# A change to a kernel

A Trainium2 kernel in raw Bass. Each change is traced through the code before it is run; then its result is given, and at the end why.

## The inputs

From the reference program:

~~~python
D_MODEL = 2048
BATCH = 1
SEQ = 128
DEPTH = 2
DEC_BATCH = 1
DEC_SEQ = 128
PAST_LEN = 128
GRID_W = 64
N_MIXERS = 2
N_HEADS = 16
HEAD_DIM = D_MODEL // N_HEADS
NA_ROWS_MAX = 8
NA_COLS = 16
RPB_R = 2 * NA_ROWS_MAX - 1
RPB_C = 2 * NA_COLS - 1
S5_CH = 16
S5_GROUPS = D_MODEL // S5_CH
S5_P = 64
Q_BLOCK = 128
EPS = 1e-6
DT_MIN = 0.001
DT_MAX = 0.1
kernel_name = "hybrid_na_s5_prefix_denoise_step"
_drawn_inputs = setup_inputs
def setup_inputs(seed: int = 0) -> dict:
    key = jax.random.key(seed)
    ks = jax.random.split(key, 32)
    f32 = jnp.float32
    d = D_MODEL
    sd = d ** -0.5
    def nrm(k, shape, s=1.0):
        return jax.random.normal(k, shape, f32) * s
    n_idx = jnp.arange(S5_P, dtype=f32)
    return {
        "x_prompt": nrm(ks[0], (BATCH, SEQ, d)),
        "x_sample": nrm(ks[1], (DEC_BATCH, DEC_SEQ, d)),
        "cache_l0_k": nrm(ks[2], (DEC_BATCH, PAST_LEN, N_HEADS, HEAD_DIM)),
        "cache_l0_v": nrm(ks[3], (DEC_BATCH, PAST_LEN, N_HEADS, HEAD_DIM)),
        "state_l1_s5": nrm(ks[4], (DEC_BATCH, 2, 2, S5_GROUPS, S5_P), 0.5),
        "c": nrm(ks[5], (DEC_BATCH, d)),
        "c_ctx": nrm(ks[6], (d,)),
        "l0_norm_g": 1.0 + nrm(ks[7], (d,), 0.1),
        "l0_w_ada": nrm(ks[8], (d, 3 * d), 0.5 * sd),
        "l0_b_ada": nrm(ks[9], (3 * d,), 0.01),
        "l0_w_in": nrm(ks[10], (d, 4 * d), sd),
        "l0_rpb": nrm(ks[11], (N_HEADS, RPB_R, RPB_C), 0.1),
        "l0_w_out": nrm(ks[12], (d, d), sd),
        "l1_norm_g": 1.0 + nrm(ks[13], (d,), 0.1),
        "l1_w_ada": nrm(ks[14], (d, 3 * d), 0.5 * sd),
        "l1_b_ada": nrm(ks[15], (3 * d,), 0.01),
        "l1_w_in": nrm(ks[16], (d, 2 * d), sd),
        "l1_a_re": -0.5 + nrm(ks[17], (2, S5_GROUPS, S5_P), 0.01),
        "l1_a_im": jnp.pi * n_idx + nrm(ks[18], (2, S5_GROUPS, S5_P), 0.01),
        "l1_log_dt": jax.random.uniform(ks[19], (2, S5_GROUPS), f32,
                                        minval=math.log(DT_MIN), maxval=math.log(DT_MAX)),
        "l1_b_re": nrm(ks[20], (2, S5_GROUPS, S5_P, S5_CH), (2.0 * S5_CH) ** -0.5),
        "l1_b_im": nrm(ks[21], (2, S5_GROUPS, S5_P, S5_CH), (2.0 * S5_CH) ** -0.5),
        "l1_c_re": nrm(ks[22], (2, S5_GROUPS, S5_CH, S5_P), (2.0 * S5_P) ** -0.5),
        "l1_c_im": nrm(ks[23], (2, S5_GROUPS, S5_CH, S5_P), (2.0 * S5_P) ** -0.5),
        "l1_d": nrm(ks[24], (d,)),
        "l1_w_glu": nrm(ks[25], (d, d), sd),
        "l1_b_glu": nrm(ks[26], (d,), 0.01),
        "l1_w_out": nrm(ks[27], (d, d), sd),
        "final_norm_g": 1.0 + nrm(ks[28], (d,), 0.1),
    }
def setup_inputs(seed=0):
    import zlib
    import numpy as np
    out = dict(_drawn_inputs(seed))
    spreads = {}
    factors = {'cache_l0_k': 2.937,
     'l0_b_ada': 4.257,
     'l0_rpb': 64.0,
     'l1_b_ada': 3.047,
     'l1_a_re': 20.615,
     'l1_b_glu': 64.0,
     'l1_c_re': 3.219,
     'l1_c_im': 3.234}
    for name, (base, spread) in spreads.items():
        noise = np.random.default_rng([zlib.crc32(name.encode()), seed]).standard_normal(out[name].shape)
        drawn = base * np.exp(spread * noise) if base else spread * noise
        out[name] = __import__('jax').numpy.asarray(drawn.astype(out[name].dtype))
    for name, factor in factors.items():
        out[name] = (out[name] * factor).astype(out[name].dtype)
    return out
~~~

## The kernel

This version passes the check below. Parts that the changes do not touch are left out, as marked.

~~~python
import math
from contextlib import ExitStack
import concourse.bass as bass
from concourse import mybir
import numpy as np
F32 = mybir.dt.float32
F32R = mybir.dt.float32r
ALU = mybir.AluOpType
ACT = mybir.ActivationFunctionType
AX = mybir.AxisListType.X
P = 128
D = 2048
KT = D // P
NS = 2
BN = 512
CK = 4
NCK = KT // CK
# ... lines 18 to 21 left out
GRID_W, NA_COLS, NA_ROWS = 64, 16, 8
NEG = -1e30
S5G, S5P, S5C = 128, 64, 16
CH = 4
NCH = P // CH
M2 = NS * NCH
NW = 4
NR = 16
GW = 2 * NR
NDL = 2 * CH - 1
NQ = 4 * NW
GQ = 2 * NR // 4
B_IN0, B_OUT0, B_IN1, B_GLU, B_OUT1, B_END = 0, 16, 20, 28, 32, 36
A_EARLY = 8
UB = 2 * NCK
NU = B_END * UB
AHEAD = 3
TG = KT // 2
STAGES = (B_IN0, B_OUT0, B_IN1, B_GLU, B_OUT1)
def table_units(n):
    if n < 12:
        steps = ((1, 3, 4, 7, 8), (11, 14, 15, 17, 18), (18, 21, 22, 27, 28))[n % 3] if n else (4, 6, 7, 9, 10)
        return tuple(UB * 4 * (n // 3) + u for u in steps)
    steps = ((2, 5, 6, 8, 9), (9, 11, 12, 14, 15), (16, 18, 19, 21, 22), (23, 25, 26, 28, 29))[n - 12]
# ... lines 46 to 49 left out
def ada_beside(b):
    if 0 <= b < 12:
        return 8 + b
# ... lines 53 to 74 stand in the diff
    return sum(1 + is_gate(ada_beside(x)) for x in range(b) if ada_beside(x) is not None)
def fin_bank(b):
    return 4 if b == B_IN1 else 7
def ada_order(b):
    return sum(ada_beside(x) is not None for x in range(b))
def build(nc, d):
    with ExitStack() as ctx:
        K = 1024
        def at(name, shape, off, dt=F32):
            return nc.alloc_sbuf_tensor_at(name, shape, dt, offset=16512 + off)
        def sem(name):
            return ctx.enter_context(nc.semaphore(name))
# ... lines 87 to 90 left out
        xhi = at("xhi", [P, KT, NS, P], 80 * K, F32R)
# ... lines 92 to 100 stand in the diff
        bT = at("bT", [P, 24, 4], m + 6 * K + 64)
# ... lines 102 to 110 left out
        ar = 176 * K
# ... lines 112 to 126 left out
        par = at("par", [P, 4, GQ, S5C], 62 * K)
        bs = at("bs", [P, 2, 4, P], m + 2 * K)
        apw = at("apw", [P, 2, CH + 1, S5G], ar + 20 * K + 256)
# ... lines 130 to 132 left out
        pw = at("pw", [P, 2, 2, CH, GQ], ar + 30 * K + 768)
        dm = at("dm", [P, 4, 2, S5C], ar + 31 * K + 256)
        tmp = at("tmp", [P, 18, S5G], 128 * K)
# ... lines 136 to 154 stand in the diff
        ps = ctx.enter_context(nc.psum_tensor("ps", [P, 8, BN], F32))
        band_d = nc.dram_tensor("band_scratch", (NW, 4, 4, 2, S5C, NDL * S5C), F32).ap()
        bt_d = nc.dram_tensor("btab_scratch", (NW, P, NR * 2 * P), F32).ap()
        ct_d = nc.dram_tensor("ctab_scratch", (NW, P, 4, 2 * CH * GQ * S5C), F32).ap()
        u_d = nc.dram_tensor("u_scratch", (NS * P, D), F32).ap()
# ... lines 160 to 166 stand in the diff
        s_ada0, s_ada1 = sem("ada_early_used"), sem("ada_used")
        s_cz, s_cond, s_adasb = sem("cond_zero"), sem("cond_ready"), sem("ada_sb")
        s_adaE, s_adaEout = sem("ada_early_fin"), sem("ada_early_out")
        s_adafin, s_adaout, s_bg = sem("ada_fin"), sem("ada_out"), sem("bgate_in")
# ... lines 171 to 177 stand in the diff
        s_ctout, s_dm, s_f = sem("c_stored"), sem("skip_in"), sem("s5_factors")
        s_band, s_bandsb, s_bandd, s_bandout = sem("band_pe"), sem("band_sb"), sem("band_d"), sem("band_stored")
        s_attin, s_kvout = sem("att_in"), sem("kv_out")
        s_qT, s_qTsb, s_kT, s_kTsb = sem("qT_pe"), sem("qT_sb"), sem("kT_pe"), sem("kT_sb")
# ... lines 182 to 185 left out
        s_u2, s_u2p = sem("u2_in"), sem("u2_ordered")
        s_uT, s_uTsb = sem("uT_pe"), sem("uT_sb")
        s_bt = [sem(f"btab_in{i}") for i in range(4)]
        s_kept, s_back = sem("x_gate_kept"), sem("x_gate_back")
        s_hyf, s_factors = sem("hy_forward"), sem("scan_factors")
        s_ct = [sem(f"ctab_in{i}") for i in range(2)]
        s_kd, s_h0, s_tact = sem("kd_in"), sem("h0_in"), sem("t_affine_act")
        s_S, s_Ssb = sem("S_pe"), sem("S_sb")
        s_scan, s_hy, s_y, s_ysb = sem("scan"), sem("hy"), sem("y_pe"), sem("y_sb")
        s_yout, s_yin = sem("y_stored"), [sem(f"y_in{i}") for i in range(NW)]
        s_yz = sem("y_times_z")
# ... lines 197 to 218 left out
        def _(sp):
# ... lines 220 to 226 left out
            def b_table_quarter(n):
# ... lines 228 to 232 left out
                if n >= 4:
                    sp.wait_ge(s_S, n - 3)
                sp.dma_start(btab[:, n % 4].rearrange("p r i c -> p (r i c)"),
                             bt_d[n // 4, :, n % 4 * 4 * 2 * P:(n % 4 + 1) * 4 * 2 * P]).then_inc(s_bt[n % 4], 16)
# ... lines 237 to 245 stand in the diff
                else:
                    sp.wait_ge(s_wused, 2 * (g - 3))
                sp.dma_start(raw[:, g % 4], d["w"][b, :, c]).then_inc(s_raw[g % 4], 16)
                b, half = (g // NCK - 1, 1) if g % NCK == 1 else (g // NCK, 0)
# ... lines 250 to 261 left out
        def _(pool):
            seq = chain(pool, s_pool)
            for name, dst in (("ldt", tmp[:, 0]), ("are", tmp[:, 1]), ("aim", tmp[:, 2])):
                pool.dma_start(dst, d[name]).then_inc(s_pole, 16)
            for st in range(NS):
                pool.dma_start(WA[:, st], d["x"][st]).then_inc(s_x, 16)
            pool.dma_start(dm[:], d["dm"][0]).then_inc(s_dm, 16)
# ... lines 269 to 284 stand in the diff
                    store_bands(w - 1)
                    pool.dma_start(dm[:], d["dm"][w]).then_inc(s_dm, 16)
                pool.wait_ge(s_bbm, n + 1)
                if n >= 1:
                    pool.wait_ge(s_band, n)
# ... lines 290 to 295 stand in the diff
                    if j == 0:
# ... lines 297 to 299 left out
                pool.wait_ge(s_ctm, 2 * (n + 1))
# ... lines 301 to 307 stand in the diff
                    for e in range(2):
                        p0 = 32 * j + 16 * e
                        pool.dma_start(band_d[w, :, j, e].rearrange("q c k -> c q k"),
                                       bands[p0:p0 + 16, :, e].rearrange("p q k c -> p q (k c)")).then_inc(s_bandout, 16)
# ... lines 312 to 318 stand in the diff
                for name, dst in (("bias", bias_b), ("kcT", kc_b), ("vc", vc_b)):
                    pool.dma_start(dst[:], d[name][hb]).then_inc(s_attin, 16)
# ... lines 321 to 366 left out
            def c_table_quarter(n):
                if n >= 2:
                    pool.wait_ge(s_y, n - 1)
                pool.dma_start(ctab[:, n % 2].rearrange("p i t g c -> p (i t g c)"), ct_d[n // 4, :, n % 4]).then_inc(s_ct[n % 2], 16)
            def local_table(w):
                if w >= 1:
                    pool.wait_ge(s_y, 4 * w)
                for e in range(2):
                    for s in range(CH):
                        p0 = e * CH * S5C + s * S5C
                        k0 = (CH - 1 - s) * S5C
                        pool.dma_start(kd[p0:p0 + S5C],
                                       band_d[w, :, :, e].rearrange("q j c k -> c (q j) k")[:, :, k0:k0 + 64]).then_inc(s_kd, 16)
            def store_u(w):
                wait_evacuated(pool, B_IN1 + w)
                for st in range(NS):
                    pool.dma_start(u_d[st * P:(st + 1) * P, w * BN:(w + 1) * BN], ub[w % 2][:, st]).then_inc(s_ubout[w % 2], 16)
                pool.wait_ge(s_ubout[w % 2], 32 * (w // 2 + 1))
            def load_u(w):
# ... lines 386 to 398 stand in the diff
                store_u(w)
                load_u(w)
                if w == 1:
# ... lines 402 to 427 stand in the diff
                               fso[:, ri].rearrange("g (d p) -> g d p", d=2)).then_inc(s_stout, 16)
# ... lines 429 to 431 left out
        def _(pe):
            mm = nc.tensor.matmul
            tr = nc.tensor.transpose
# ... lines 435 to 497 left out
            def transposed(i, g):
                n = TG * i + g
                src = (WA, WA, WA, Y, WA)[i]
                if i in (0, 2):
                    pe.wait_ge(s_xn, 4 * (i // 2) + g // 2 + 1)
                if i == 3:
                    pe.wait_ge(s_yin[g // 2], 16)
                if g >= AHEAD:
                    pe.wait_ge(s_xlo, n - AHEAD + 1)
                for k in range(2):
                    for st in range(NS):
# ... lines 509 to 516 stand in the diff
                    wait_evacuated(pe, b - 2)
                pe.wait_ge(s_lo, k0 + 1)
                s = k0 % 4
                for k in range(2):
                    kt = 2 * u + k
                    for st in range(NS):
                        acc = ps[:, 2 * (b % 2) + st]
                        mm(acc, xhi[:, kt, st], whi[:, s, k], start=kt == 0, stop=False)
                        mm(acc, xhi[:, kt, st], wlo[:, k0 // 2 % 4, k0 % 2, k], start=False, stop=False)
                        last = mm(acc, xlo[:, kt, st], whi[:, s, k], start=False, stop=kt == KT - 1)
                last.then_inc(s_wused, 1)
# ... lines 528 to 532 left out
            def attention(hb, b, u):
# ... lines 534 to 576 left out
            def modulation(b, u):
# ... lines 578 to 595 left out
                if a1 is not None and u % 4 == 3:
                    for c in (u // 2 - 1, u // 2):
                        if c == 0:
                            pe.wait_ge(s_adasb, A_EARLY + ada_order(b))
# ... lines 600 to 616 stand in the diff
                    pe.wait_ge(s_uTsb, 2 * (w + 1))
                pe.wait_ge(s_bt[q], 16 * (w + 1))
                if n >= 1:
                    pe.wait_ge(s_Ssb, 4 * n)
                for ri in range(2):
                    for k in range(4):
                        for e in range(2):
                            h = slice(e * M2, (e + 1) * M2)
                            c0 = (4 * ri + k) * M2
                            last = mm(ps[:, (4, 7)[e], c0:c0 + M2], btab[h, q, k, ri],
# ... lines 627 to 642 stand in the diff
                    for e in range(2):
                        h = slice(e * M2, (e + 1) * M2)
                        mm(out[k][e], utf[h, w, 4 * q + k], kd[h, 4 * q + k], start=k == 0, stop=False)
                for k in range(4):
# ... lines 647 to 692 stand in the diff
            act.wait_ge(s_const, 16 * 6)
            act.wait_ge(s_cz, 1)
            af(cT32[:, :, 0:NS], condT[:], ACT.Silu).then_inc(s_cond, 1)
# ... lines 696 to 723 left out
            def tables(k):
                for n in range(NQ):
                    units = table_units(n)
                    for half in range(2):
                        if k == units[1] + half:
                            if n >= 1:
                                act.wait_ge(s_bsout[half], 16 * n)
                            act.wait_ge(s_btT, 2 * n + half + 1)
                            af(bs[:, half].rearrange("p x c -> p (x c)"), ps[:, 5 + half], ACT.Copy).then_inc(s_bs, 1)
                            c0 = (n % 4 * 2 + half) * BN
                            act.wait_ge(s_bs, 2 * n + half + 1)
                            act.dma_start(bt_d[n // 4, :, c0:c0 + BN], bs[:, half].rearrange("p x c -> p (x c)")).then_inc(s_bsout[half], 16)
                    if k == units[3]:
                        if n >= 4 and n % 4 == 0:
                            act.wait_ge(s_bandout, 128 * (n // 4))
                        act.wait_ge(s_band, n + 1)
                        bank = ps[:, 5]
                        af(bands[:, n % 4, :, CH - 1:NDL], bank[:, 0:P].rearrange("p (e k c) -> p e k c", e=2, c=S5C), ACT.Copy)
                        af(bands[:, n % 4, :, 0:CH - 1], bank[:, P:2 * P].rearrange("p (e k c) -> p e k c", e=2, c=S5C)[
                            :, :, 0:CH - 1], ACT.Copy).then_inc(s_bandsb, 1)
# ... lines 744 to 816 left out
            def s5_ordered(w):
                act.wait_ge(s_u2, 64 * (w + 1))
                if w >= 1:
                    act.wait_ge(s_uT, 2 * w)
                for e in range(2):
                    dst = u2p[:].rearrange("p v (e t c) -> p v e t c", e=2, t=CH)[:, :, e]
                    af(dst, u2[:, :, e].rearrange("p t (v c) -> p v t c", c=S5C), ACT.Copy).then_inc(s_u2p, 1)
# ... lines 824 to 830 stand in the diff
                if n == 0:
                    act.wait_ge(s_kept, 32)
                    act.wait_ge(s_xn, 8)
# ... lines 834 to 888 stand in the diff
                    if ada_order(b) > 2:
                        act.wait_ge(s_adafin, fins(b - 1))
                    af(adasb[:, a % 2], ps[:, 4], ACT.Copy).then_inc(s_adasb, 1)
                if 0 <= b < B_OUT0:
                    attention(b // 4, b % 4, u)
                tables(k)
# ... lines 895 to 901 stand in the diff
                        w = b - B_IN1
# ... lines 903 to 909 left out
                    if B_IN1 + NW <= b < B_GLU:
                        c0 = (b - B_IN1 - NW) * BN
# ... lines 912 to 920 left out
                    if B_GLU <= b < B_OUT1:
                        for st in range(NS):
                            n = NS * (b - B_GLU) + st
                            act.wait_ge(s_evV, NS * (B_IN1 - B_OUT0) + n + 1)
# ... lines 925 to 933 stand in the diff
        def _(dve):
# ... lines 935 to 982 left out
            seq(tt(t0, t2, aim, ALU.mult))
            seq(tt(f_im, f_im, t0, ALU.subtract))
            tt(ff[:, 1], f_im, den, ALU.mult).then_inc(s_f, 1)
# ... lines 986 to 993 stand in the diff
                bre, bim = par[:, 0], par[:, 1]
                m2g = m2[:, 0:GQ * S5C].rearrange("p (g c) -> p g c", c=S5C)
                fre, fim = [ff[:, i, n * GQ:(n + 1) * GQ].unsqueeze(2).to_broadcast([P, GQ, S5C]) for i in range(2)]
# ... lines 997 to 1007 left out
                for ri in range(2):
                    out = bt[:, ri].rearrange("p g k -> p (g k)")
                    times(out, pw[:, 0, 0], bb[:, ri])
                    seq(times(m2[:], pw[:, 0, 1], bb[:, 1 - ri]))
# ... lines 1012 to 1017 stand in the diff
                def times(dst, power, v):
                    return tt(dst.rearrange("p (t g c) -> p t g c", t=CH, c=S5C),
# ... lines 1020 to 1038 left out
            def tables(k):
                for n in range(NQ):
                    units = table_units(n)
                    if k == units[0]:
                        b_table(n)
                    if k == units[2]:
                        c_table(n)
                    if k == units[4]:
                        add_diagonals(n)
# ... lines 1048 to 1121 left out
            def modulation(b, u):
                a0 = ada_beside(b - 1)
                if a0 is None or not (u == 3 or u == 5 and is_gate(a0)):
                    return
                part = (u - 3) // 2
                dve.wait_ge(s_adafin, fins(b - 1) + part + 1)
                i = a0 % 4
                if is_gate(a0):
                    dve.wait_ge(s_bg, 16 * (4 * (a0 // 12) + i + 1))
                    if a0 >= 12:
                        wait_evacuated(dve, b - 1)
                    tt(gate[:, part, i * BN:(i + 1) * BN], ps[:, fin_bank(b)], bgate[:], ALU.add).then_inc(s_adaout, 1)
                else:
                    val = ps[:, fin_bank(b), 0:4 * NS].rearrange("p (k s) -> p k s", s=NS)
                    scale = a0 % 12 >= 4
                    shift_or_scale((None, val) if scale else (val, None), a0 // 12, a0 - 4 * scale, 4 * i, 4, s_adaout)
            def residual(b, lay, buf):
                c0 = b % 4 * BN
# ... lines 1140 to 1143 left out
                for st in range(NS):
                    last = tt(X[:, st, c0:c0 + BN], X[:, st, c0:c0 + BN], buf[:, st], ALU.add)
# ... lines 1146 to 1214 stand in the diff
                    cols = slice(w * BN, (w + 1) * BN)
                    tt(WA[:, :, cols], WA[:, :, cols], Y[:, :, cols], ALU.mult).then_inc(s_yz, 1)
                    dve.wait_ge(s_yz, w + 1)
# ... lines 1218 to 1220 left out
                if u == UB - 1:
# ... lines 1222 to 1225 left out
                    if b == B_IN1 - 1:
# ... lines 1227 to 1233 stand in the diff
                            if n >= 2:
                                dve.wait_ge(s_gsig, n - 1)
                            tt(tg[:, st], ps[:, 2 * (b % 2) + st], bglu[:, c0:c0 + BN], ALU.add).then_inc(s_evV, 1)
                        for st in range(NS):
# ... lines 1238 to 1240 left out
                            tt(g_, g_, tg[:, 2 + st], ALU.mult).then_inc(s_g, 1)
                    if b == B_OUT1:
# ... lines 1243 to 1250 stand in the diff
                        for g in range(AHEAD):
# ... lines 1252 to 1299 left out
    c0 = np.clip(q % GRID_W - NA_COLS // 2, 0, GRID_W - NA_COLS)
# ... lines 1301 to 1309 left out
    st = i["state_l1_s5"][0].reshape(2, 2, NW, 2, NR, S5P)
    h0 = np.zeros((2, S5P, NW, 2, NR, 2, NS), f)
    h0[..., 1] = st.transpose(0, 5, 2, 1, 4, 3)
# ... lines 1313 to 1328 left out
~~~

## The check

Each version is built for the chip and then run in the instruction-level simulator with its race detector on. The run must end, and the outputs must be finite and agree with the reference within bounds. A version can fail by a data race, a semaphore race, a deadlock, NaN or inf, wrong values, a read of memory that it has not written, or a refusal by the build. The simulator fills memory that was never written with NaN and refuses most reads of bytes that still belong to an earlier tile.

## Change 1, to the kernel above

~~~diff
--- before.py
+++ after.py
@@ -53,22 +53,33 @@
     if B_OUT0 <= b < B_OUT0 + 4:
         return 20 + b - B_OUT0
     return None
-U_AT = tuple(UB * (B_IN1 + 1 + w) + 4 for w in range(NW))
-S_AT = tuple(x + 2 for x in U_AT[:2]) + (UB * 24 + 4, UB * 25 + 4)
-SCAN_AT = (S_AT[0] + 4, S_AT[1] + 4, S_AT[2] + 4, S_AT[3] + 4)
+B_PAIR = B_GLU
+ORDER_AT = tuple(UB * (B_IN1 + 1 + w) + 4 for w in range(NW))
+U_AT = tuple(x + 2 for x in ORDER_AT)
+S_AT = tuple(x + 2 for x in U_AT[:2]) + (198, 206)
+SCAN_AT = tuple(x + 4 for x in S_AT)
 TICKS = 2
-LAG = TICKS * (SCAN_AT[1] - SCAN_AT[0])
-SLOT = 2 * 2 * GW * NCH
 HY_AT = tuple(x + NCH // TICKS for x in SCAN_AT)
-Y_AT = tuple(x + 1 for x in HY_AT)
+Y_AT = tuple(x + 3 for x in HY_AT)
+X_AT = {226: 3, 230: 4, 231: 5, 234: 6, 235: 7}
+YZ_AT = (230, 231, 234, 236)
+BT_FROM = 84
+def place(k):
+    j = k - UB * B_PAIR
+    if 0 <= j < 2 * UB:
+        return B_PAIR + j // 2 % 2, 2 * (j // 4) + j % 2
+    return k // UB, k % UB
 def s5_at(starts, n, k):
     return next(((w, k - x) for w, x in enumerate(starts) if 0 <= k - x < n), None)
 def quarters_at(starts, k):
     return [(w, q) for w, x in enumerate(starts) for q in range(4) if x + (q // 2 if w == NW - 1 else q) == k]
-def ahead(b, u):
-    if b != B_GLU:
-        return (u + AHEAD,) if u + AHEAD < TG else ()
-    return {0: (3,), 1: (4,), 2: (5,), 5: (6,), 6: (7,)}.get(u, ())
+def ahead(k):
+    b, u = k // UB, k % UB
+    if b in (B_PAIR, B_PAIR + 1):
+        return (X_AT[k],) if k in X_AT else ()
+    return (u + AHEAD,) if b in STAGES and u + AHEAD < TG else ()
+def stage(k):
+    return max(i for i, b in enumerate(STAGES) if UB * b <= k)
 def is_gate(a):
     return a % 12 >= 8
 def fins(b):
@@ -92,9 +103,9 @@
         xlo = at("xlo", [P, KT, NS, P], 96 * K, F32R)
         X = at("X", [P, NS, D], 112 * K)
         gate = at("gate", [P, NS, D], 128 * K)
-        WA = at("WA", [P, NS, D], 144 * K + 4 * LAG)
+        WA = at("WA", [P, NS, D], 144 * K)
         m = 160 * K
-        ident = at("ident", [P, P], m + 512)
+        ident = at("ident", [P, P], m)
         selbc = at("selbc", [P, NS, P], m + K)
         coef = at("coef", [P, NW, 2, 2, 2 * GW], m + 2 * K)
         sel2 = at("sel2", [P, NS], m + 6 * K)
@@ -136,19 +147,18 @@
         btab = at("btab", [P, 4, 4, 2, P], 48 * K)
         ctab = at("ctab", [P, 2, 2, CH, GQ, S5C], 64 * K)
         kd = at("kd", [P, NR, CH * S5C], 72 * K)
-        t12 = at("t12", [P, 4, 2, 2 * GW], 76 * K)
-        states = at("states", [P, 2 * SLOT + LAG], 112 * K)
-        sb = [states[:, i * (SLOT + LAG):i * (SLOT + LAG) + SLOT].rearrange("p (i x k) -> p i x k", i=2, k=NCH) for i in range(2)]
-        ub = [at(f"ub{i}", [P, NS, BN], (148 + 8 * i) * K + 4 * LAG) for i in range(2)]
+        t12 = at("t12", [P, 2, 2, 2, 2 * GW], 76 * K)
+        sb = at("sb", [P, 2, NCH, 2, 2 * GW], 112 * K)
+        ub = [at(f"ub{i}", [P, NS, BN], (148 + 8 * i) * K) for i in range(2)]
         utf = at("utf", [P, NW, NR, M2], ar)
-        hy = at("hy", [P, 2, 2, 16, NCH], ar + 16 * K)
+        hy = at("hy", [P, 2, 2, 8, NCH, NS], ar + 16 * K)
         u2p = at("u2p", [P, 8, 2 * CH * S5C], ar + 24 * K)
         h0 = at("h0", [P, NW, 2, 2 * GW], ar + 28 * K)
         fs = at("fs", [P, 2, S5G], ar + 30 * K)
         fso = at("fso", [P, 2, P], ar + 24 * K)
         u2 = at("u2", [P, CH, 2, P], m + 8 * K)
         ys = at("ys", [P, CH, NR * S5C], m + 12 * K)
-        Y = at("Y", [P, NS, D], 112 * K)
+        Y = at("Y", [P, NS, D], 48 * K)
         bglu = at("bglu", [P, D], ar)
         gfin = at("gfin", [P, D], ar + 8 * K)
         tg = at("tg", [P, 4, BN], ar + 16 * K)
@@ -160,7 +170,8 @@
         x_keep = nc.dram_tensor("x_keep", (P, NS * D), F32).ap()
         gate_keep = nc.dram_tensor("gate_keep", (P, NS * D), F32).ap()
         y_d = nc.dram_tensor("y_scratch", (NS * P, D), F32).ap()
-        s_const, s_pole, s_par, s_x = sem("const_in"), sem("poles_in"), sem("params_in"), sem("x_in")
+        s_const, s_pole, s_x = sem("const_in"), sem("poles_in"), sem("x_in")
+        s_parb, s_parc = sem("b_params_in"), sem("c_params_in")
         s_raw = [sem(f"raw_in{i}") for i in range(4)]
         s_araw = [sem(f"araw_in{i}") for i in range(2)]
         s_hi, s_lo, s_wused = sem("w_hi"), sem("w_lo"), sem("w_used")
@@ -171,7 +182,8 @@
         s_evA, s_evV = sem("acc_evacuated_act"), sem("acc_evacuated_dve")
         s_tp, s_taff, s_xhi, s_xlo = sem("t_pe"), sem("t_affine"), sem("x_hi"), sem("x_lo")
         s_dve, s_pool = sem("dve_order"), sem("pool_order")
-        s_ang, s_exp, s_pow, s_pw = sem("s5_angles"), sem("s5_exp"), sem("s5_powers"), sem("quarter_powers")
+        s_ang, s_exp, s_pow = sem("s5_angles"), sem("s5_exp"), sem("s5_powers")
+        s_pwb, s_pwc = sem("b_powers"), sem("c_powers")
         s_btm, s_btT, s_bs = sem("b_table"), sem("b_tr"), sem("b_staged")
         s_bsout = [sem(f"b_stored{i}") for i in range(2)]
         s_ctm, s_ends, s_bbm = sem("c_table"), sem("c_ends"), sem("bb_ready")
@@ -237,9 +249,10 @@
             for c in range(2):
                 sp.dma_start(araw[:, c], d["wada"][ada_beside(0), :, c]).then_inc(s_araw[c], 16)
             for g in range(B_END * NCK):
-                b, c = g // NCK, g % NCK
+                b, u = place(2 * g)
+                c = u // 2
                 for n in range(NQ):
-                    if g == (84 if n < 4 else (S_AT[n // 4 - 1] + n % 4 + 8) // 2):
+                    if g == (BT_FROM if n < 4 else (S_AT[n // 4 - 1] + n % 4 + 8) // 2):
                         b_table_quarter(n)
                 if g < 4:
                     sp.wait_ge(s_ada0, A_EARLY * NCK - 3 + g)
@@ -269,16 +282,19 @@
             seq(nc.gpsimd.memset(bbf[:], 0.0))
             seq(nc.gpsimd.memset(bbb[:], 0.0))
             fwd, bwd = slice(0, S5P), slice(S5P, P)
-            def quarter_inputs(n):
-                pool.dma_start(par[:], d["par"][n]).then_inc(s_par, 16)
+            def b_inputs(n):
+                a = apw[:, :, :, n * GQ:(n + 1) * GQ]
+                pool.dma_start(par[:, 0:2], d["par"][n, :, 0:2]).then_inc(s_parb, 16)
                 pool.wait_ge(s_pow, 1)
-                gs = slice(n * GQ, (n + 1) * GQ)
-                a = apw[:, :, :, gs]
                 seq(nc.gpsimd.tensor_copy(pw[fwd, 0], a[fwd][:, :, ::-1][:, :, 1:CH + 1]))
-                seq(nc.gpsimd.tensor_copy(pw[bwd, 0], a[bwd][:, :, 0:CH]))
+                nc.gpsimd.tensor_copy(pw[bwd, 0], a[bwd][:, :, 0:CH]).then_inc(s_pwb, 1)
+                pool.wait_ge(s_pwb, n + 1)
+            def c_inputs(n):
+                a = apw[:, :, :, n * GQ:(n + 1) * GQ]
+                pool.dma_start(par[:, 2:4], d["par"][n, :, 2:4]).then_inc(s_parc, 16)
                 seq(nc.gpsimd.tensor_copy(pw[fwd, 1], a[fwd][:, :, 1:CH + 1]))
-                nc.gpsimd.tensor_copy(pw[bwd, 1], a[bwd][:, :, ::-1][:, :, 0:CH]).then_inc(s_pw, 1)
-                pool.wait_ge(s_pw, n + 1)
+                nc.gpsimd.tensor_copy(pw[bwd, 1], a[bwd][:, :, ::-1][:, :, 0:CH]).then_inc(s_pwc, 1)
+                pool.wait_ge(s_pwc, n + 1)
             def quarter(n):
                 w = n // 4
                 if n >= 1 and n % 4 == 0:
@@ -290,6 +306,10 @@
                     pool.wait_ge(s_ctout, 16 * n)
                 seq(nc.gpsimd.tensor_copy(bbf[fwd], bb[fwd]))
                 seq(nc.gpsimd.tensor_copy(bbb[bwd], bb[bwd]))
+                if n + 1 < NQ:
+                    pool.wait_ge(s_btm, 2 * (n + 1))
+                    b_inputs(n + 1)
+                pool.wait_ge(s_parc, 16 * (n + 1))
                 for j in (0, CH + 1):
                     seq(nc.gpsimd.tensor_copy(ce[:, 0, j], par[:, 2]))
                     last = nc.gpsimd.tensor_scalar(ce[:, 1, j], par[:, 3], -1.0, None, ALU.mult)
@@ -301,7 +321,7 @@
                 pool.dma_start(ct_d[w, :, n % 4].rearrange("p (i x) -> p i x", i=2),
                                ce[:, :, 1:CH + 1].rearrange("p i t g c -> p i (t g c)")).then_inc(s_ctout, 16)
                 if n + 1 < NQ:
-                    quarter_inputs(n + 1)
+                    c_inputs(n + 1)
             def store_bands(w):
                 pool.wait_ge(s_bandd, 4 * (w + 1))
                 for j in range(4):
@@ -312,7 +332,8 @@
             def gate_bias(i):
                 pool.dma_start(bgate[:], d["bgate"][i].partition_broadcast(P)).then_inc(s_bg, 16)
             gate_bias(0)
-            quarter_inputs(0)
+            b_inputs(0)
+            c_inputs(0)
             for hb in range(NH // HB):
                 if hb >= 1:
                     pool.wait_ge(s_pv, hb)
@@ -386,13 +407,13 @@
                 if w >= 1:
                     pool.wait_ge(s_u2p, 2 * w)
                 for gh in range(2):
-                    for e in range(2):
-                        c0 = w * BN + e * 256 + gh * P
-                        pool.dma_start(u2[gh * M2:(gh + 1) * M2, :, e],
-                                       u_d[:, c0:c0 + P].rearrange("(m t) c -> m t c", t=CH)).then_inc(s_u2, 16)
+                    for st in range(NS):
+                        src = u_d[st * P:(st + 1) * P, w * BN:(w + 1) * BN]
+                        pool.dma_start(u2[gh * M2 + st:(gh + 1) * M2:NS],
+                                       src.rearrange("(k t) (e g c) -> k t e g c", t=CH, e=2, g=2)[:, :, :, gh]).then_inc(s_u2, 16)
                 pool.wait_ge(s_u2, 64 * (w + 1))
             def load_y(w):
-                pool.wait_ge(s_yout, 32 * (w + 1))
+                pool.wait_ge(s_yout, 64 * (w + 1))
                 cols = slice(w * BN, (w + 1) * BN)
                 pool.dma_start(Y[:, :, cols], y_d[:, cols].rearrange("(s p) c -> p s c", s=NS)).then_inc(s_yin[w], 16)
             for w in range(NW):
@@ -402,26 +423,27 @@
                     local_table(0)
                     c_table_quarter(0)
                     c_table_quarter(1)
-            for n in range(2, NQ - 2):
+            for n in range(2, 10):
                 c_table_quarter(n)
                 if n % 4 == 1:
                     local_table(n // 4)
+            pool.wait_ge(s_S, 4 * NW)
+            load_y(0)
+            load_y(1)
+            for n in range(10, 14):
+                c_table_quarter(n)
+            local_table(3)
             pool.dma_start(bglu[:], d["b_glu"].partition_broadcast(P)).then_inc(s_vec, 16)
+            load_y(2)
+            c_table_quarter(14)
+            c_table_quarter(15)
             pool.wait_ge(s_hy, 12)
-            pool.wait_ge(s_hyf, 12)
-            for w in range(3):
-                load_y(w)
-            c_table_quarter(NQ - 2)
-            c_table_quarter(NQ - 1)
+            pool.dma_start(X[:].rearrange("p s c -> p (s c)"), x_keep).then_inc(s_back, 16)
             load_y(3)
             pool.wait_ge(s_hy, 16)
-            pool.wait_ge(s_hyf, 16)
             pool.dma_start(gate[:].rearrange("p s c -> p (s c)"), gate_keep).then_inc(s_back, 16)
             pool.wait_ge(s_y, 4 * NW)
             pool.dma_start(gfin[:], d["g_fin"].partition_broadcast(P)).then_inc(s_vec, 16)
-            pool.wait_ge(s_tp, 4 * TG)
-            pool.wait_ge(s_yz, 4)
-            pool.dma_start(X[:].rearrange("p s c -> p (s c)"), x_keep).then_inc(s_back, 16)
             pool.wait_ge(s_fso, 1)
             for ri in range(2):
                 pool.dma_start(d["new_state"][:, ri].rearrange("d g p -> g d p"),
@@ -509,8 +531,7 @@
                         last = tr(ps[:, 5 + n % 3, (2 * k + st) * P:(2 * k + st + 1) * P],
                                   src[:, st, (2 * g + k) * P:(2 * g + k + 1) * P], ident[:])
                 last.then_inc(s_tp, 1)
-            def unit(b, u):
-                k0 = UB * b + u
+            def unit(k0, b, u):
                 if b in STAGES:
                     pe.wait_ge(s_xlo, TG * STAGES.index(b) + u + 1)
                 if u == 0 and b >= 2:
@@ -600,17 +621,16 @@
                         n = NCK * ada_order(b) + c
                         pe.wait_ge(s_araw[n % 2], 16 * (n // 2 + 1))
                         ada_chunk(4, araw[:, n % 2], c).then_inc(s_ada1, 1)
-            def s5_transposed(w, i):
-                n = 2 * w + i
-                if i == 0:
-                    pe.wait_ge(s_u2p, 2 * (w + 1))
-                if w == 0 and i == 0:
+            def s5_transposed(w):
+                pe.wait_ge(s_u2p, 2 * (w + 1))
+                if w == 0:
                     pe.wait_ge(s_adaout, fins(B_END))
-                if n >= 1:
-                    pe.wait_ge(s_uTsb, n)
-                for v in range(4):
-                    last = tr(ps[:, 5, v * P:(v + 1) * P], u2p[:, 4 * i + v], ident[:])
-                last.then_inc(s_uT, 1)
+                else:
+                    pe.wait_ge(s_uTsb, 2 * w)
+                for i in range(2):
+                    for v in range(4):
+                        last = tr(ps[:, 5 + i, v * P:(v + 1) * P], u2p[:, 4 * i + v], ident[:])
+                    last.then_inc(s_uT, 1)
             def s5_sums(w, q):
                 n = 4 * w + q
                 if q == 0:
@@ -627,16 +647,17 @@
                                       utf[h, w, 4 * q + k], start=True, stop=True)
                 last.then_inc(s_S, 1)
             def y_bank(n):
-                return ps[:, 6 if n < 4 * (NW - 1) else 4, 0:4 * M2]
+                return ps[:, 6 if n < 8 else 4, 0:4 * M2]
             def s5_outputs(w, q):
                 n = 4 * w + q
                 pe.wait_ge(s_hy, n + 1)
-                pe.wait_ge(s_hyf, n + 1)
                 pe.wait_ge(s_ct[n % 2], 16 * (n // 2 + 1))
                 pe.wait_ge(s_kd, 16 * 8 * (w + 1))
                 if n >= 1:
                     pe.wait_ge(s_ysb, n)
-                if n == 4 * (NW - 1):
+                if n == 0:
+                    pe.wait_ge(s_uTsb, 2 * NW)
+                if n == 8:
                     pe.wait_ge(s_Ssb, 4 * 4 * NW)
                 out = [[y_bank(n)[e * M2:(e + 1) * M2, k * M2:(k + 1) * M2] for e in range(2)] for k in range(4)]
                 for k in range(4):
@@ -647,46 +668,46 @@
                     for ri in range(2):
                         for e in range(2):
                             last = mm(out[k][e].rearrange("p (t c) -> p t c", c=S5C),
-                                      hy[:, n % 2, ri, 4 * k + 2 * e:4 * k + 2 * e + 2].rearrange("p x j -> p (x j)"),
+                                      hy[:, n % 2, ri, 2 * k + e].rearrange("p k s -> p (k s)"),
                                       ctab[:, n % 2, ri, :, 2 * k + e], start=False, stop=(k, ri) == (3, 1))
                 last.then_inc(s_y, 1)
             def s5_beside(k):
-                if s5_at(U_AT, 2, k):
-                    s5_transposed(*s5_at(U_AT, 2, k))
+                if k in U_AT:
+                    s5_transposed(U_AT.index(k))
                 if s5_at(S_AT, 4, k):
                     s5_sums(*s5_at(S_AT, 4, k))
                 for w, q in quarters_at(Y_AT, k):
                     s5_outputs(w, q)
-                if k == Y_AT[NW - 1] + 5:
+                if k == Y_AT[NW - 1] + 4:
                     pe.wait_ge(s_scan, NW)
                     pe.wait_ge(s_ysb, 4 * NW)
                     for ri in range(2):
                         last = tr(ps[:, 4, ri * P:(ri + 1) * P], fs[:, ri], ident[:])
                     last.then_inc(s_fsT, 1)
-            for b in range(B_END):
-                if b == B_OUT0:
+            for k in range(NU):
+                b, u = place(k)
+                if u == 0 and b == B_OUT0:
                     pe.wait_ge(s_og, 8)
-                if b == B_IN1:
+                if u == 0 and b == B_IN1:
                     pe.wait_ge(s_bandd, NQ)
                     pe.wait_ge(s_bs, 2 * NQ)
-                if b == B_GLU:
+                if u == 0 and b == B_GLU:
                     pe.wait_ge(s_uTsb, 2 * NW)
                     pe.wait_ge(s_Ssb, 4 * 4 * NW)
-                    pe.wait_ge(s_ysb, 4 * (NW - 1))
-                if b == B_OUT1:
+                    pe.wait_ge(s_ysb, 8)
+                if u == 0 and b == B_OUT1:
                     pe.wait_ge(s_g, 8)
-                if b in STAGES:
+                if u == 0 and b in STAGES:
                     for g in range(AHEAD):
                         transposed(STAGES.index(b), g)
-                for u in range(UB):
-                    for g in ahead(b, u) if b in STAGES else ():
-                        transposed(STAGES.index(b), g)
-                    unit(b, u)
-                    if b < B_OUT0:
-                        attention(b // 4, b, u)
-                    tables(UB * b + u)
-                    modulation(b, u)
-                    s5_beside(UB * b + u)
+                for g in ahead(k):
+                    transposed(stage(k), g)
+                unit(k, b, u)
+                if b < B_OUT0:
+                    attention(b // 4, b, u)
+                tables(k)
+                modulation(b, u)
+                s5_beside(k)
         @block.scalar
         def _(act):
             af = nc.scalar.activation
@@ -824,7 +845,7 @@
             def s5_transposed(w, i):
                 act.wait_ge(s_uT, 2 * w + i + 1)
                 dst = utf[:, w].rearrange("p (g v) m -> p v g m", g=2)[:, 4 * i:4 * i + 4]
-                af(dst, ps[:, 5].rearrange("p (v g m) -> p v g m", v=4, g=2), ACT.Copy).then_inc(s_uTsb, 1)
+                af(dst, ps[:, 5 + i].rearrange("p (v g m) -> p v g m", v=4, g=2), ACT.Copy).then_inc(s_uTsb, 1)
             def s5_sums(w, q):
                 n = 4 * w + q
                 act.wait_ge(s_S, n + 1)
@@ -834,55 +855,60 @@
                 if w >= 2:
                     act.wait_ge(s_scan, w - 1)
                     act.wait_ge(s_hy, 4 * (w - 2) + q + 1)
-                    act.wait_ge(s_hyf, 4 * (w - 2) + q + 1)
                 for e in range(2):
-                    bank = ps[:, (4, 7)[e]].rearrange("p (i r s k) -> p i r s k", i=2, r=4, k=NCH)
-                    dst = sb[w % 2][:, :, 16 * q:16 * q + 16].rearrange("p i (r e s) k -> p i r e s k", e=2, s=NS)[:, :, :, e]
-                    af(dst[0:S5P], bank[0:S5P], ACT.Copy).then_inc(s_Ssb, 1)
-                    af(dst[S5P:P], bank[S5P:P, :, :, :, ::-1], ACT.Copy).then_inc(s_Ssb, 1)
-            def s5_backward(w, q):
+                    bank = ps[:, (4, 7)[e]].rearrange("p (i r k s) -> p i r k s", i=2, r=4, s=NS)
+                    dst = sb[:, w % 2, :, :, 16 * q:16 * q + 16].rearrange("p k i (r e s) -> p i r e k s", e=2, s=NS)[:, :, :, e]
+                    nc.scalar.copy(dst[0:S5P], bank[0:S5P]).then_inc(s_Ssb, 1)
+                    nc.scalar.copy(dst[S5P:P], bank[S5P:P, :, :, ::-1]).then_inc(s_Ssb, 1)
+            def s5_entering(w, q):
                 n = 4 * w + q
                 act.wait_ge(s_scan, w + 1)
                 if n >= 2:
                     act.wait_ge(s_y, n - 1)
-                dst = hy[S5P:P, n % 2]
-                af(dst[:, :, :, NCH - 1], h0[S5P:P, w, :, 16 * q:16 * q + 16], ACT.Copy)
-                af(dst[:, :, :, 0:NCH - 1], sb[w % 2][S5P:P, :, 16 * q:16 * q + 16, 0:NCH - 1][:, :, :, ::-1],
-                   ACT.Copy).then_inc(s_hy, 1)
+                xs = slice(16 * q, 16 * q + 16)
+                first = h0[:, w, :, xs].rearrange("p i (x s) -> p i x s", s=NS)
+                src = sb[:, w % 2, 0:NCH - 1, :, xs].rearrange("p k i (x s) -> p i x k s", s=NS)
+                fwd, bwd = hy[0:S5P, n % 2], hy[S5P:P, n % 2]
+                af(fwd[:, :, :, 0], first[0:S5P], ACT.Copy)
+                af(bwd[:, :, :, NCH - 1], first[S5P:P], ACT.Copy)
+                nc.scalar.copy(fwd[:, :, :, 1:NCH], src[0:S5P])
+                nc.scalar.copy(bwd[:, :, :, 0:NCH - 1], src[S5P:P, :, :, ::-1]).then_inc(s_hy, 1)
             def s5_outputs(w, q):
                 n = 4 * w + q
                 if w >= 1 and q == 0:
-                    act.wait_ge(s_yout, 32 * w)
+                    act.wait_ge(s_yout, 64 * w)
                 act.wait_ge(s_y, n + 1)
-                bank = ps[:, 6 if n < 4 * (NW - 1) else 4, 0:4 * M2]
+                bank = ps[:, 6 if n < 8 else 4, 0:4 * M2]
                 dst = ys[:, :, 64 * q:64 * q + 64].rearrange("p t (r c) -> p t r c", r=4)
                 af(dst, bank.rearrange("p (r t c) -> p t r c", r=4, t=CH), ACT.Gelu_apprx_tanh).then_inc(s_ysb, 1)
                 if q == 3:
                     act.wait_ge(s_ysb, n + 1)
                     for e in range(2):
                         c0 = w * BN + e * 256
-                        act.dma_start(y_d[:, c0:c0 + 256].rearrange("(m t) c -> m t c", t=CH),
-                                      ys[e * M2:(e + 1) * M2]).then_inc(s_yout, 16)
+                        for st in range(NS):
+                            act.dma_start(y_d[st * P:(st + 1) * P, c0:c0 + 256].rearrange("(k t) c -> k t c", t=CH),
+                                          ys[e * M2 + st:(e + 1) * M2:NS]).then_inc(s_yout, 16)
             def s5_beside(k):
-                if s5_at(U_AT, 1, k):
-                    s5_ordered(s5_at(U_AT, 1, k)[0])
-                if s5_at(U_AT, 2, k):
-                    s5_transposed(*s5_at(U_AT, 2, k))
+                if k in ORDER_AT:
+                    s5_ordered(ORDER_AT.index(k))
+                if k in U_AT:
+                    for i in range(2):
+                        s5_transposed(U_AT.index(k), i)
                 for w, q in quarters_at(Y_AT, k):
                     s5_outputs(w, q)
                 for w, q in quarters_at(HY_AT, k):
-                    s5_backward(w, q)
+                    s5_entering(w, q)
                 if s5_at(S_AT, 4, k):
                     s5_sums(*s5_at(S_AT, 4, k))
-                if k == Y_AT[NW - 1] + 5:
+                if k == Y_AT[NW - 1] + 4:
                     act.wait_ge(s_fsT, 1)
                     af(fso[:].rearrange("p i c -> p (i c)"), ps[:, 4, 0:2 * P], ACT.Copy).then_inc(s_fso, 1)
             for k in range(-4, NU):
                 if k + 4 < NU:
                     split(k + 4)
-                b, u = k // UB, k % UB
-                for g in ahead(b, u) if b in STAGES else ():
-                    high(STAGES.index(b), g)
+                b, u = place(k) if k >= 0 else (-1, UB + k)
+                for g in ahead(k):
+                    high(stage(k), g)
                 if k >= 0 and u == 0 and ada_beside(b - 1) is not None:
                     a = ada_beside(b - 1)
                     act.wait_ge(s_ada1, NCK * ada_order(b))
@@ -895,7 +921,7 @@
                 s5_beside(k)
                 if u == UB - 1:
                     if 0 <= b < B_GLU and not B_OUT0 <= b < B_IN1:
-                        act.wait_ge(s_wused, UB * (b + 1))
+                        act.wait_ge(s_wused, k + 1)
                     if 0 <= b < B_OUT0:
                         evacuate_in0(b)
                     if B_IN1 <= b < B_IN1 + NW:
@@ -925,9 +951,9 @@
                             if n >= 2:
                                 act.wait_ge(s_g, n - 1)
                             af(tg[:, 2 + st], tg[:, st], ACT.Sigmoid).then_inc(s_gsig, 1)
-                    if b + 1 in STAGES:
+                    if k + 1 in [UB * x for x in STAGES]:
                         for g in range(AHEAD):
-                            high(STAGES.index(b + 1), g)
+                            high(STAGES.index((k + 1) // UB), g)
             act.wait_ge(s_stat, 26)
             scale_rows(2, X, WA)
         @block.vector
@@ -986,8 +1012,8 @@
             dve.wait_ge(s_f, 1)
             mean_squares(0)
             def b_table(n):
-                dve.wait_ge(s_par, 16 * (n + 1))
-                dve.wait_ge(s_pw, n + 1)
+                dve.wait_ge(s_parb, 16 * (n + 1))
+                dve.wait_ge(s_pwb, n + 1)
                 if n >= 1:
                     dve.wait_ge(s_ends, n)
                     dve.wait_ge(s_btT, 2 * n)
@@ -1012,6 +1038,8 @@
                     tt(out, out, m2[:], ALU.add if ri else ALU.subtract).then_inc(s_btm, 1)
                     dve.wait_ge(s_btm, 2 * n + ri + 1)
             def c_table(n):
+                dve.wait_ge(s_parc, 16 * (n + 1))
+                dve.wait_ge(s_pwc, n + 1)
                 if n >= 1:
                     dve.wait_ge(s_ctout, 16 * n)
                     dve.wait_ge(s_band, n)
@@ -1146,69 +1174,50 @@
                 last.then_inc(s_x2, 1)
                 dve.wait_ge(s_x2, b % 4 + 1 + 4 * lay)
             def scan(*steps):
-                (w, k), lanes = steps[0], len(steps)
-                for w_, k_ in steps:
-                    if k_ == 0:
-                        dve.wait_ge(s_Ssb, 4 * 4 * (w_ + 1))
-                        if w_ == 0:
+                chains = []
+                for w, k in steps:
+                    if k == 0:
+                        dve.wait_ge(s_Ssb, 4 * 4 * (w + 1))
+                        if w == 0:
                             dve.wait_ge(s_h0, 16)
                             dve.wait_ge(s_factors, 1)
-                first = w % 2 * (SLOT + LAG) + k
-                nxt = states[:, first - k:first - k + lanes * SLOT].rearrange("p (n x k) -> p n x k", n=2 * lanes, k=NCH)[:, :, :, k]
-                if k == 0:
-                    now = h0[:, w]
-                else:
-                    now = states[:, first - k:first - k + lanes * SLOT].rearrange("p (n x k) -> p n x k", n=2 * lanes, k=NCH)[:, :, :, k - 1]
-                t = t12[:, 0:2 * lanes]
-                seq(tt(t, coef[:, w:w + lanes].rearrange("p w s d x -> p (w s) d x"),
-                       now.unsqueeze(2).to_broadcast([P, 2 * lanes, 2, 2 * GW]), ALU.mult))
+                    now = h0[:, w] if k == 0 else sb[:, w % 2, k - 1]
+                    t = t12[:, w % 2]
+                    last = tt(t, coef[:, w], now.unsqueeze(2).to_broadcast([P, 2, 2, 2 * GW]), ALU.mult)
+                    chains.append((sb[:, w % 2, k], t))
+                seq(last)
                 for half in range(2):
-                    src = t12[:, half:2 * lanes:2]
-                    out = nxt.rearrange("p (n d) x -> p n d x", d=2)
-                    seq(tt(out, out, src, ALU.add))
+                    for nxt, t in chains:
+                        last = tt(nxt, nxt, t[:, half], ALU.add)
+                    seq(last)
             def scanned(w):
-                fin = sb[w % 2][:, :, :, NCH - 1].rearrange("p i (r e s) -> p i e r s", e=2, s=NS)
+                fin = sb[:, w % 2, NCH - 1].rearrange("p i (r e s) -> p i e r s", e=2, s=NS)
                 for e in range(2):
                     g0 = w * GW + e * NR
                     last = nc.vector.tensor_copy(fs[:, :, g0:g0 + NR], fin[:, :, e, :, 0])
                 last.then_inc(s_scan, 1)
-            def s5_forward(w, q):
-                n = 4 * w + q
-                if q == 0:
-                    dve.wait_ge(s_scan, w + 1)
-                if n >= 2:
-                    dve.wait_ge(s_y, n - 1)
-                dst = hy[0:S5P, n % 2]
-                nc.vector.tensor_copy(dst[:, :, :, 0], h0[0:S5P, w, :, 16 * q:16 * q + 16])
-                nc.vector.tensor_copy(dst[:, :, :, 1:NCH],
-                                      sb[w % 2][0:S5P, :, 16 * q:16 * q + 16, 0:NCH - 1]).then_inc(s_hyf, 1)
             def s5_beside(k):
-                for w, q in quarters_at(HY_AT, k):
-                    s5_forward(w, q)
                 for i in range(TICKS):
                     due = [(w, TICKS * (k - x) + i) for w, x in enumerate(SCAN_AT) if 0 <= TICKS * (k - x) + i < NCH]
-                    if len(due) == 2 and due[0][0] % 2 == 0 and due[0][1] - due[1][1] == LAG and due[1][1] > 0:
+                    if due:
                         scan(*due)
-                    else:
-                        for step in due:
-                            scan(step)
                     for w, step in due:
                         if step == NCH - 1:
                             scanned(w)
             for k in range(-4, NU):
                 if k + 4 < NU:
                     split(k + 4)
-                b, u = k // UB, k % UB
-                for g in ahead(b, u) if b in STAGES else ():
-                    i = STAGES.index(b)
+                b, u = place(k) if k >= 0 else (-1, UB + k)
+                for g in ahead(k):
+                    i = stage(k)
                     if i in (0, 2) and g % 2 == 0:
                         modulated(i, g)
                     low(i, g)
                 if k >= 0:
                     modulation(b, u)
                 s5_beside(k)
-                if b == B_GLU and u >= 4:
-                    w = u - 4
+                if k in YZ_AT:
+                    w = YZ_AT.index(k)
                     if w == 0:
                         wait_evacuated(dve, B_GLU - 1)
                     dve.wait_ge(s_yin[w], 16)
@@ -1227,7 +1236,7 @@
                         mean_squares(1)
                     if B_GLU <= b < B_OUT1:
                         c0 = (b - B_GLU) * BN
-                        dve.wait_ge(s_wused, UB * (b + 1))
+                        dve.wait_ge(s_wused, k + 1)
                         dve.wait_ge(s_vec, 32)
                         for st in range(NS):
                             n = NS * (b - B_GLU) + st
@@ -1243,8 +1252,8 @@
                         dve.wait_ge(s_back, 32)
                     if b >= B_OUT1:
                         residual(b, 1, tg)
-                    if b + 1 in STAGES:
-                        i = STAGES.index(b + 1)
+                    if k + 1 in [UB * x for x in STAGES]:
+                        i = STAGES.index((k + 1) // UB)
                         if i in (0, 2):
                             for g in range(0, AHEAD, 2):
                                 modulated(i, g)
~~~

### Trace

1. The diff, in order.
 - Schedule: `ORDER_AT`, `U_AT`, `S_AT`, `SCAN_AT`, `HY_AT` and `Y_AT` change, and `place` interleaves blocks 28 and 29.
 - Layout: `WA`, `ident` and `ub` move. `sb` becomes one tensor at 112K. `hy` and `t12` are reshaped. `Y` goes to 48K.
 - Semaphores: `s_par` and `s_pw` each split into b and c halves.
 - SP: weight order follows `place`.
 - Pool: `b_inputs`/`c_inputs`, strided `u2` loads, and a new order of `load_y`, `X`, `gate` and table loads.
 - PE: `s5_transposed` fills banks 5 and 6, outputs move to bank 4 from n=8, and `s_hyf` waits go.
 - ACT: `s5_entering` now writes both halves of `hy`, with 4 y stores per w.
 - DVE: `s5_forward` is removed, and `scan` runs up to two chains.

2. Numbers. UB=8, NCH=32, TICKS=2. `ORDER_AT`=172,180,188,196; `U_AT`=174,182,190,198; `S_AT`=176,184,198,206; `SCAN_AT`=180,188,202,210; `HY_AT`=196,204,218,226; `Y_AT`=199,207,221,229. For w<3 quarter q sits at x+q; for w=3 at x+q//2.

3. Layout. `sb` is 2*32*2*64*4 = 32 KiB, 112K to 144K, so slot 0 covers `X` and slot 1 covers `gate`. `WA` runs 144K to 160K and `ident` starts at 160K. `Y` takes 48K to 64K, exactly `btab`; `load_y(0)` follows `pool.wait_ge(s_S, 4 * NW)`, after the last read of `btab`. The `X` reload follows `s_hy` 12, which comes after the last read of slot 0. These close.

4. Parameter halves. May `b_inputs(n+1)` overwrite `par[:, 0:2]` while `b_table(n)` reads? It follows `pool.wait_ge(s_btm, 2 * (n + 1))`, raised by the last op of `b_table(n)`. The c half is rewritten after `s_ctm` 2(n+1). `c_table` gained waits on `s_parc` and `s_pwc`. Closed.

5. Row order m=(k s). `u2[gh*64+st::2]` takes 32 partitions [32,4,2,128], and the source has the same shape. `bank` reads as (i r k s), `hy` gives (k s), and `ys[e*M2+st::2]` stores back by st. The y stores count 64 per w, matching the waits at 64*w and 64*(w+1). Whether the builder takes a four-dim DRAM source here is not shown; the Trainium skill does not say. Values agree.

6. Scan. For w=1 and w=2 at k=202 the chains use `t12[:, 1]`, `t12[:, 0]` and `sb` slots 1 and 0, which are distinct. Each `seq(last)` falls after both chains' ops. Slot reuse: ACT `s5_sums(2,q)` waits `s_scan` 1 and `s_hy` q+1. Data order closes.

7. `place`: k=224,225 give (28,0),(28,1), then 226,227 give (29,0),(29,1), and 236..239 give (28,6),(28,7),(29,6),(29,7). Block 29 uses banks 2 and 3. Its units have no `s_xlo` wait, but each follows the block 28 unit with the same u, which had it. `X_AT` supplies g=3 at 226 before u=3 at 229, and g=7 at 235 before u=7 at 237. Closed.

8. Order around k=198 and 199, where the second pair's sums now meet the first pair's outputs. ACT `s5_beside(k)` runs ordered, transposed, outputs, entering, then sums. At 196, entering(0,0) raises `s_hy` to 1; at 197, entering(0,1) raises it to 2. Neither has the `s_y` wait, since n<2. At 198 ACT first evacuates both transposes of w=3 (`s_uTsb` 8), then reaches entering(0,2) with n=2: `act.wait_ge(s_y, n - 1)` needs `s_y` >= 1. Only after that comes `s5_sums(2,0)`, whose four copies would raise `s_Ssb` from 32 to 36.

9. Can PE supply `s_y` 1 while ACT stands there? PE at 198 transposes w=3, then runs sums(2,0), n=8, which needs `s_Ssb` >= 32. That holds, since w=0 and w=1 gave 16 each. `s_y` first rises in `s5_outputs(0,0)`, placed at `Y_AT[0]`=199. PE `s5_beside` calls `s5_sums` before `s5_outputs`. At 199, `s5_at(S_AT, 4, 199)` yields (2,1), n=9, and `pe.wait_ge(s_Ssb, 4 * n)` needs 36. `s_Ssb` stands at 32 until ACT runs sums(2,0), which is behind entering(0,2).

10. Does another increment break this? `s_Ssb` is raised only by ACT's sums copies and `s_y` only by PE outputs. Each sequencer reads its instructions in program order, so neither can pass its wait. The loop is ACT entering(0,2) waits `s_y` 1; PE output n=0 stands behind PE sums n=9; that waits `s_Ssb` 36; and those increments stand behind entering(0,2). In the old schedule `Y_AT` was `HY_AT`+1 and the second pair's sums started at 196, with outputs before entering on ACT; the gap of 3 is new.

11. A second place, w=3. ACT at 227 runs entering(3,3), n=15, needing `s_y` 14. PE output n=13 at 229 needs `s_ysb` 13, which comes from ACT's output copy of n=12 at its k=229, after 227. This is another closed loop, later in the run.

12. Weighing. Memory, indices and bank moves hold in the printed lines. The ACT and PE queues block each other at k=198/199 on every schedule, with a second loop at 227/229 behind it. The forecast is a deadlock, first at entering(0,2) against sums(2,1). The remaining doubt is the four-dim DMA in the build.

Verdict before the run: it deadlocks (chance of passing: 3 in 100).

### Result

The version deadlocked.

~~~text
DeadlockException: Deadlock detected!
simulate(): machine quiescent with 51 timeline(s) still parked — deadlock:
  core 0 I-11244: parked on SemWait { wait: SyncWait { sync_type: semaphore, id: 111, ant_name: Some("w_hi"), wait_mode: sem_ge_imm, wait_value: Some(204), wait_reg: None }, receive_overhead_ns: 7 }
  core 0 I-1307: parked on SemWait { wait: SyncWait { sync_type: semaphore, id: 192, ant_name: Some("y_pe"), wait_mode: sem_ge_imm, wait_value: Some(1), wait_reg: None }, receive_overhead_ns: 8 }
  core 0 I-543: parked on SemWait { wait: SyncWait { sync_type: semaphore, id: 188, ant_name: Some("S_pe"), wait_mode: sem_ge_imm, wait_value: Some(10), wait_reg: None }, receive_overhead_ns: 0 }
  core 0 I-5788: parked on SemWait { wait: SyncWait { sync_type: semaphore, id: 189, ant_name: Some("S_sb"), wait_mode: sem_ge_imm, wait_value: Some(36), wait_reg: None }, receive_overhead_ns: 29 }
[cut]
~~~

## Trying a fix

Steps 8 to 10 found it: `S_sb` 36 is the wait of PE's `s5_sums(2, 1)`; the `y_pe` 1 printed is Pool's, in `c_table_quarter(2)`, and `s5_entering(0, 2)` waits for the same value. `Y_AT` set it off. Outputs must start by 198, yet not before that unit's transposes; step 11's loop needs 227.

~~~diff
--- before.py
+++ after.py
@@ -61,5 +61,5 @@
 TICKS = 2
 HY_AT = tuple(x + NCH // TICKS for x in SCAN_AT)
-Y_AT = tuple(x + 3 for x in HY_AT)
+Y_AT = tuple(x + lag for x, lag in zip(HY_AT, (2, 2, 2, 1)))
 X_AT = {226: 3, 230: 4, 231: 5, 234: 6, 235: 7}
 YZ_AT = (230, 231, 234, 236)
~~~

`Y_AT` becomes 198, 206, 220, 227. At 198 PE needs only `s_Ssb` 32 and `s_uTsb` 8 before output 0, and ACT evacuates both transposes first. At 227 ACT evacuates outputs 12 and 13 before `s5_entering(3, 2)`, so `s_y` 13 and 14 can arrive. Table loads and `load_y` waits still precede their readers in the printed order. No tile or bank moves. The remaining risk is a race or a wrong value that the deadlock hid, likely in left-out lines. Chance of passing: 77 in 100.

The patched version passed the check.

The run confirms that the new placement ends the deadlock and leaves outputs and races in order in this check; the patched version was not run on a chip. It cures the fault, giving up one unit of the gap between `HY_AT` and `Y_AT`, two for w=3. "Must start by 198" holds only with PE's order kept: outputs called before sums would break that loop at 199 too. "Needs only" is false: `s_hy` 1, `s_ct[0]` 16, `s_kd` 128, `s_u2p` 8 and, for the sums of n=8, `s_bt[0]` 48 are awaited too.

## Why change 1 failed

The rule comes from the code: each engine runs its block in program order, so two engines block each other when each increment stands behind the other's wait. A chip would hang too, since the waits and increments are part of the program. Before the change `Y_AT` was `HY_AT`+1: PE's output n=0 stood at 195, one unit before ACT's wait in `s5_entering`'s predecessor at 196.

The trace in hindsight. The forecast of a deadlock was right, by the real cause; steps 8 to 10 decided it. The second loop of step 11 holds by the code, though no run reached it. In the patched version outputs 12 and 13 stand at 227, where ACT calls them before entering 14 and 15. The trace left out a loop of the first form at 206/207: entering n=6 wants `s_y` 5, while PE's sums n=13 wants `s_Ssb` 52 ahead of output n=4. The patched version puts that output at 206. Step 2 sets no limit on its x+q//2 for w=3: `quarters_at` gives it for `HY_AT` and `Y_AT`, but the sums go by `s5_at`, which puts quarter q of w=3 at `S_AT[3]`+q, so n=13 stands at 207. The builder doubt of steps 5 and 12 is settled for this check: the program was built and simulated.

To carry over. When a schedule table changes where one engine's increment stands against another engine's wait for it, list both engines' calls in order for the ticks around the two, and look for a wait in front of the producer whose increment stands behind the first wait. Do so for each w, the doubled-up last one included.
